# A change to a kernel

A Trainium2 kernel in raw Bass. Each change is traced through the code before it is run; then its result is given, and at the end why.

## The inputs

From the reference program:

~~~python
D_MODEL = 1024
BATCH = 1
SEQ = 256
DEPTH = 2
CTX_LEN = 256
GRID_W = 64
N_EVEN = (DEPTH + 1) // 2
N_ODD = DEPTH // 2
A_GROUPS = 4
A_GROUP_DIM = 128
A_WIDTH = A_GROUPS * A_GROUP_DIM
A_CHUNK = 128
B_HEADS = 4
B_HEAD_DIM = 128
B_WIDTH = B_HEADS * B_HEAD_DIM
B_CONV = 3
GDN_CHUNK = 64
AB_SPLITS = (A_WIDTH, 2 * A_WIDTH, 2 * A_WIDTH + 3 * B_WIDTH, 2 * A_WIDTH + 4 * B_WIDTH,
             2 * A_WIDTH + 4 * B_WIDTH + 2 * B_HEADS)
AB_IN = 2 * A_WIDTH + 4 * B_WIDTH + 4 * B_HEADS
AB_MIX = A_WIDTH + B_WIDTH
C_HEADS = 8
C_NOPE = 128
C_ROPE = 64
C_VDIM = 128
C_Q_LORA = 384
C_KV_LORA = 256
C_IN = C_Q_LORA + C_KV_LORA + C_ROPE
Q_BLOCK = 128
ROPE_THETA = 10000.0
D_FF = 2816
FFN_CONV = 3
EPS = 1e-6
DEPTH_2 = 1
HEAD_DIM = 64
MIX_WIDTH = D_MODEL
N_HEADS_A = (MIX_WIDTH // 2) // HEAD_DIM
N_HEADS_B = (MIX_WIDTH // 2) // HEAD_DIM
D_NOPE = HEAD_DIM
D_ROPE = HEAD_DIM // 2
KV_RANK = 2 * HEAD_DIM
V_DIM = HEAD_DIM
IDX_HEADS = 8
IDX_DIM = HEAD_DIM
TOPK_MAX = 256
def setup_inputs(seed=0):
    out = dict(first_inputs(seed))
    for name, value in second_inputs(seed + 1).items():
        if name != "x":
            out[name + "_2"] = value
    return out
def setup_inputs(seed=0):
    import zlib
    import numpy as np
    out = dict(_drawn_inputs(seed))
    spreads = {}
    factors = {'a_ln_g': 5.429,
     'a_ln_b': 7.828,
     'b_norm_g': 3.759,
     'mla_q_norm_g': 8.0,
     'mla_kv_norm_g': 4.925,
     'kv_norm_g_2': 8.0,
     'norm_cross_g_2': 8.0,
     'norm_mem_g_2': 8.0,
     'norm_mlp_g_2': 9.67,
     'norm_final_g_2': 7.434}
    for name, (base, spread) in spreads.items():
        noise = np.random.default_rng([zlib.crc32(name.encode()), seed]).standard_normal(out[name].shape)
        drawn = base * np.exp(spread * noise) if base else spread * noise
        out[name] = __import__('jax').numpy.asarray(drawn.astype(out[name].dtype))
    for name, factor in factors.items():
        out[name] = (out[name] * factor).astype(out[name].dtype)
    return out
~~~

## The kernel

This version passes the check below. Parts that the changes do not touch are left out, as marked.

~~~python
from contextlib import ExitStack
import concourse.bass as bass
from concourse import mybir
P = 128
D = 1024
KC = D // P
SEQ = 256
T2 = 2 * SEQ
D_FF = 2816
FC = D_FF // P
D_FF_2 = 4096
HEADS = 4
# ... lines 13 to 43 left out
B0, T0 = {}, {}
_b = _t = 0
for _name, _nb, _nt in STAGES:
    B0[_name], T0[_name] = _b, _t
# ... lines 48 to 50 left out
NORMS = [("n1_0", 8, T2), ("n2_0", 8, T2), ("n1_1", 8, T2), ("cq", 3, SEQ), ("ckv", 2, T2), ("mem", 8, SEQ), ("n2_1", 8, SEQ), ("final1", 8, SEQ),
         ("mix", 8, SEQ), ("kv2", 1, SEQ), ("cross", 8, SEQ), ("mlp", 8, SEQ), ("final2", 8, SEQ)]
NORM_I = {n: i for i, (n, _, _) in enumerate(NORMS)}
SPLIT = {"n1_0", "n2_0", "n1_1", "cq", "ckv", "n2_1", "mix", "cross", "mem", "mlp"}
MODULATED = {"n1_0": (0, 0), "n2_0": (0, 3), "n1_1": (1, 0), "n2_1": (1, 3)}
NORM_C0, NORM_S0 = {}, {}
_c = _s = 0
for _name, _nc, _ in NORMS:
# ... lines 59 to 65 stand in the diff
PAIRS = (A_ALL - A_FIRST) // 2
PAIR_OPS = (7, KC)
def tables():
# ... lines 69 to 105 left out
def lay_out(a):
# ... lines 107 to 116 left out
    def blocks(w, pad=0):
# ... lines 118 to 183 left out
DONE_BLOCK, DONE_TILE = {}, {}
def count_signals():
    n = 0
    for name, nb, nt in STAGES:
        b, t = B0[name], T0[name]
        if name in ("uq", "ukv_k"):
            per = 3 if name == "uq" else 2
# ... lines 191 to 213 left out
def two_blocks_kernel(nc, x_in, mem_in, a_head, a_stream, w_stream, cols, gdn_tables, late_tables, ident, ws_t, bs_row, ln_rows, w_uk, w_uv, out):
    F32, F32R = mybir.dt.float32, mybir.dt.float32r
    ALU, ACT, AX = mybir.AluOpType, mybir.ActivationFunctionType, mybir.AxisListType
    ds = bass.ds
    ctx = ExitStack()
    with ctx:
        base = -(-nc.sbuf_base // 64) * 64
        end = nc.sbuf_usable_end // 32 * 32
        cursor = [base]
        def place(name, shape, dt=F32):
            size = 4
            for s in shape[1:]:
                size *= s
            size = -(-size // 32) * 32
            t = nc.alloc_sbuf_tensor_at(name, shape, dt, offset=cursor[0])
            cursor[0] += size
            assert cursor[0] <= end, (name, cursor[0] - end)
            return t
# ... lines 232 to 236 left out
        X = place("x", [P, KC, T2])
        C = place("cols_sb", [P, NCOLS])
        MOD = place("mod", [P, 2, 6, KC, 2])
# ... lines 240 to 246 left out
        TMP = place("tmp", [P, KC, T2])
        after_tmp = cursor[0]
        HH = place("h_high", [P, KC, T2], F32R)
        HL = place("h_low", [P, KC, T2], F32R)
        zone = cursor[0]
        cursor[0] = after_tmp
        A16 = place("a_first", [P, A_FIRST, BLOCK])
        MR = place("mod_rows", [2, 4, 512])
        cursor[0] = tmp_at
# ... lines 256 to 262 stand in the diff
        ACC1 = place("mod_sums1", [P, 2, 2, 256])
        cursor[0] = tmp_at
        GA = place("gate_a", [40, T2])
# ... lines 266 to 269 left out
        cursor[0] = tmp_at
# ... lines 271 to 275 left out
        cursor[0] = decay_at
        VN = place("v_new", [P, 2, HEADS, P])
        cursor[0] = decay_at
        ONQ = place("out_squares", [P, HEADS, SEQ])
        cursor[0] = decay_at
# ... lines 281 to 283 left out
        cursor[0] = zone
# ... lines 285 to 297 left out
        cursor[0] = inverse_at
# ... lines 299 to 303 left out
        cursor[0] = after_tmp
        VB = place("v_beta", [P, 4, HEADS, P])
        KBG = place("k_beta_g", [P, 4, HEADS, P])
# ... lines 307 to 314 stand in the diff
        PROD1 = place("mod_products1", [P, 4, 256])
        cursor[0] = zone
        LTAB = place("late_tab", [P, NLATE])
        late = cursor[0]
# ... lines 319 to 328 left out
        cursor[0] = late
        AH1 = place("act_high1", [P, FC, SEQ], F32R)
        AL1 = place("act_low1", [P, FC, SEQ], F32R)
        cursor[0] = late
# ... lines 333 to 346 left out
        cursor[0] = late
        QC = place("cross_q", [P, 8, SEQ])
        cursor[0] = late
# ... lines 350 to 352 left out
        cursor[0] = a_ring_at
        WH2 = place("w_high2", [P, 2, BLOCK], F32R)
        cursor[0] = late_end
        WL2 = place("w_low2", [P, 2, BLOCK], F32R)
        cursor[0] = tmp_at
# ... lines 358 to 367 left out
        def lead(name):
            return 2 if B0[name] < B0["in1"] else 3
# ... lines 370 to 373 left out
        PL = [ctx.enter_context(nc.psum_tensor(f"proj{i}", [P, 512], F32)) for i in range(2)]
# ... lines 375 to 386 left out
        def sem(name):
            return ctx.enter_context(nc.semaphore(name))
        cols_in, x_ready, gdn_in, ws_in, late_in, uk_in, mem_ready, out_done = map(
            sem, ("cols_in", "x_ready", "gdn_in", "ws_in", "late_in", "uk_in", "mem_ready", "out_done"))
        a_first = [sem(f"a_first{i}") for i in range(4)]
        w_landed = [sem(f"w_landed{i}") for i in range(4)]
        a_landed = [sem(f"a_landed{i}") for i in range(2)]
        w_high, w_low, pe_done, tile_out, a_used = map(sem, ("w_high_ready", "w_low_ready", "pe_done", "tile_out", "a_used"))
        cond_ready, mod_ready, init, m_sum, m_rows, m_done = map(
# ... lines 396 to 402 stand in the diff
                 "gv_t gv_vb gv_k lv_ct lv_m lv_m1 lv_x lv_tu uw_ready u_out w_out s_init on_sq on_ss on_root on_std on_bc on_n on_y on_hi y_b "
                 "vt_t vt_out ln_mean ln_sq ln_std ln_r ln_n ln_g ln_v sp_s sp_y sp_hi y_a").split()
        G = {n: sem(n) for n in names}
        sc_w, sc_v, sc_s, sc_state = ([sem(f"{n}{d}") for d in range(2)] for n in ("scan_w", "scan_v", "scan_s", "scan_state"))
        names = ("rp_m rp_d at_s at_m at_p at_n at_t at_pt at_o at_hi at_y ol_out ol_o ix_l ix_r ix_a am_ready we_t we_ready ct_t ct_out "
                 "ql_m ql_out").split()
        A = {n: sem(n) for n in names}
        class Layer:
            def __init__(self, name, heads, key_tiles, per_group, a0, e0, masked, scale):
# ... lines 412 to 421 left out
        LAT = slice(SEQ, T2)
        CTX = slice(0, SEQ)
# ... lines 424 to 444 left out
        def _(pe):
# ... lines 446 to 452 left out
            def free_bank(t, off=0):
                pe.wait_ge(tile_out, t + 1 + off)
            def tile(n, t, x, width, off=0, ready=None):
# ... lines 456 to 462 left out
                last.then_inc(pe_done, 1)
            def h_ready(name):
                return lambda k: (n_lo, NORM_S0[name] + k + 1)
            def mod_pair(h, acc, b, at, off=0):
# ... lines 467 to 472 left out
                last.then_inc(m_done, 1)
# ... lines 474 to 505 left out
                tile(s, s, slice(0, T2), T2, 0, None if s else h_ready("n1_0"))
# ... lines 507 to 539 left out
            pe.wait_ge(mod_ready, 2)
# ... lines 541 to 547 left out
            pe.wait_ge(tile_out, 27)
# ... lines 549 to 703 left out
                    tile(B0["out0"] + s, T0["out0"] + s, slice(0, T2), T2, 2 * i)
            for s in (6, 7):
                tile(B0["out0"] + s, T0["out0"] + s, slice(0, T2), T2)
# ... lines 707 to 745 left out
            def project(name, x, width, ready=None, loops=2):
                with pe.Fori(0, loops) as i:
                    for s in range(4):
                        tile(B0[name] + s, T0[name] + s, x, width, 4 * i, ready if s == 0 else None)
# ... lines 750 to 758 left out
            def chunks(name, per, xh, xl, ready):
                done = -1
                for m in range(dict((s, n) for s, _, n in STAGES)[name]):
                    t = T0[name] + m
                    free_bank(t)
                    for k in range(per):
                        n, w = B0[name] + (m * per + k) // 8, slice((m * per + k) % 8 * P, ((m * per + k) % 8 + 1) * P)
                        if n != done:
                            weights(n)
                            done = n
# ... lines 769 to 793 left out
            def rotate(tiles, r0, some):
                for i in some:
                    x, t, which = tiles[i]
                    pe.wait_ge(tile_out, t + 3)
# ... lines 798 to 806 left out
            pe.wait_ge(tile_out, T0["out1"] + 2)
# ... lines 808 to 880 left out
            pe.wait_ge(tile_out, T0["out2"] + 2)
# ... lines 882 to 895 left out
            def dsa_out(h):
# ... lines 897 to 900 left out
                mm(PL[pair % 2][po:po + 64, 0:SEQ], WUV[:, h, :], OL[:, h % 2, :], start=True, stop=True).then_inc(A["ol_o"], 1)
# ... lines 902 to 915 left out
            pe.wait_ge(tile_out, T0["xo"] + 2)
# ... lines 917 to 930 left out
            def down2(i):
                for m in range(2):
                    t = T0["dn2"] + m
                    free_bank(t, 2 * i)
                    for k in range(32):
# ... lines 936 to 941 left out
                        if k % 8 == 7:
                            last.then_inc(pe_done, 1)
# ... lines 944 to 947 left out
        def _(sp):
# ... lines 949 to 999 left out
            for k in range(0, KC, 4):
                sp.wait_ge(n_xn, NORM_C0["final2"] + k + 4)
                sp.dma_start(out[:, k:k + 4, :], X[:, k:k + 4, LAT]).then_inc(out_done, 16)
            sp.wait_ge(out_done, 32)
        @block.gpsimd
        def _(pool):
            nc.gpsimd.memset(ONES[:], 1.0).then_inc(init, 1)
            for k in range(2):
                nc.gpsimd.memset(XP[:, k, :, 0:1], 0.0).then_inc(m_done, 1)
# ... lines 1009 to 1011 left out
            pool.wait_ge(mod_ready, 1)
            pool.dma_start(GTAB[:], gdn_tables).then_inc(gdn_in, 16)
            def mod_pair(h, acc, prod, off):
                n = 1 + PAIR_OPS[0] * h
                def summed(*operands):
                    nonlocal n
                    pool.wait_ge(m_acc[0], n + PAIR_OPS[0] * off)
                    nc.gpsimd.tensor_tensor(*operands, ALU.add).then_inc(m_acc[0], 1)
                    n += 1
                pool.wait_ge(m_done, h + 1 + off)
                o = acc[:, h % 2, 0, :]
                for half in range(2):
# ... lines 1024 to 1028 left out
                    nc.gpsimd.tensor_tensor(prod[:], w, vector.unsqueeze(2).to_broadcast([P, 4, 256]), ALU.mult).then_inc(m_acc[0], 1)
# ... lines 1030 to 1041 left out
            for st in range(2):
                for q in range(4):
# ... lines 1044 to 1049 left out
                    nc.gpsimd.tensor_tensor(q_decayed(st, q), QKV[:, 0:HEADS, tok], ER[:, z % 2, :, :], ALU.mult).then_inc(G["gb_q"], 1)
                for k, (lev, q) in enumerate(LEVELS):
# ... lines 1052 to 1059 left out
                    nc.gpsimd.tensor_tensor(CT[:, b, :, :], AT[:, q, :, :], mask, ALU.mult).then_inc(G["lv_ct"], 1)
# ... lines 1061 to 1064 left out
                    if st == 0 and k >= 20:
                        x = UV[:, 4:8, (k - 20) * P:(k - 19) * P]
                        pool.wait_ge(G["ln_g"], k - 19)
                        pool.wait_ge(ws_in, 48)
                        nc.gpsimd.tensor_tensor(x, x, LNR[:, 1, :, :], ALU.add).then_inc(G["ln_v"], 1)
            pool.wait_ge(n_lo, NORM_S0["n2_0"] + KC)
# ... lines 1071 to 1081 stand in the diff
        PJF = PJ[:].rearrange("p a b -> p (a b)")
        QCF = QC[:].rearrange("p a b -> p (a b)")
        QKVF = QKV[:].rearrange("p a b -> p (a b)")
        XF = X[:].rearrange("p a b -> p (a b)")
        MODF = MOD[:].rearrange("p a b c d -> p (a b c d)")
# ... lines 1087 to 1105 left out
        def _(act):
            f = nc.scalar.activation
            steps = [0]
            def link(ins):
                steps[0] += 1
                ins.then_inc(act_step, 1)
                act.wait_ge(act_step, steps[0])
            def split(n, off=0):
# ... lines 1114 to 1116 left out
                if n >= 2:
                    act.wait_ge(pe_done, DONE_BLOCK[slot_before(n)] + off)
                f(wh(n), RAW[:, n % 4, :], ACT.Copy).then_inc(w_high, 1)
            def done(t, off=0):
                act.wait_ge(pe_done, DONE_TILE[t] + off)
# ... lines 1122 to 1128 left out
            def square(name, k, ready):
                act.wait_ge(*ready)
                f(squares(name, k), norm_src(name, k), ACT.Square).then_inc(n_sq, 1)
            def norm_root(name):
# ... lines 1133 to 1136 left out
                for t in range(width // P):
                    last = f(STD[:, t:t + 1], SUMS[t][:, 0:1], ACT.Sqrt, scale=1.0 / features, bias=col("eps"))
                last.then_inc(n_root, 1)
            def norm_high(name, some=None):
                _, nch, width = NORMS[NORM_I[name]]
                if name not in SPLIT:
                    return
                for k in some or range(nch):
# ... lines 1145 to 1151 stand in the diff
                    else:
                        f(norm_dst(name, k, 0), TMP[:, k, 0:width], ACT.Copy).then_inc(n_hi, 1)
            def norm_end(name):
                norm_root(name)
                norm_high(name)
            def norm(name, ready):
                norm_start(name)
# ... lines 1159 to 1183 stand in the diff
                act.wait_ge(conv_done, cv + k + 1 + per * it)
                n = width // SEQ
                f(XP[:, k % 2, 0:n, 1:SEQ + 1], PL[t % 2][:, 0:width].rearrange("p (s t) -> p s t", s=n), ACT.Copy)
                f(C1[:, k % 2, 0:width], PL[t % 2][:, 0:width], ACT.Identity, scale=C[:, ds(taps + 3 * k + 1 + 3 * per * it, 1)]).then_inc(tile_out, 1)
# ... lines 1188 to 1196 left out
            for g in range(4):
                act.wait_ge(m_sum, g + 1)
                f(MR[0:2, g, :], MROWS[g][0:2, :], ACT.Copy).then_inc(m_rows, 1)
            for j in range(2):
                f(SM[:, j:j + 1], col("one"), ACT.Copy).then_inc(tile_out, 1)
# ... lines 1202 to 1204 left out
            with act.Fori(0, 2) as i:
                for s in range(4):
                    split(s + 2, 4 * i)
                    done(s, 4 * i)
                    f(UVF[:, ds(s * T2 + 4 * T2 * i, T2)], PL[s % 2][:], ACT.Gelu).then_inc(tile_out, 1)
            with act.Fori(0, 3) as i:
                for s in range(4):
# ... lines 1212 to 1214 left out
                    f(QKVF[:, ds(s * T2 + 4 * T2 * i, T2)], C1[:, s % 2, :], ACT.Silu).then_inc(silu_done, 1)
            act.wait_ge(silu_done, 12)
            for t in range(20, 24):
# ... lines 1218 to 1224 left out
                f(GATE[:, t - 20, :], PL[t % 2][:], ACT.Silu).then_inc(tile_out, 1)
# ... lines 1226 to 1232 left out
            f(SM[:, 2:3], col("one"), ACT.Copy).then_inc(tile_out, 1)
# ... lines 1234 to 1245 left out
            def spatial_gate(k):
                if k in (10, 12):
                    for t in (k - 10, k - 9):
                        act.wait_ge(G["vt_t"], t + 1)
                        f(UV[:, 4:8, t * P:(t + 1) * P], PL[t % 2][:].rearrange("p (a b) -> p a b", a=4), ACT.Copy, accum_out=SM[:, 50 + t:51 + t]).then_inc(G["vt_out"], 1)
# ... lines 1251 to 1256 left out
                if k == 16:
                    act.wait_ge(G["ln_sq"], 4)
                    f(SM[:, 58:62], SM[:, 58:62], ACT.Sqrt, scale=1.0 / 512, bias=col("eps")).then_inc(G["ln_std"], 1)
            def out_squares(st):
                f(ONQ[:], QKV[:, 8:12, st * SEQ:(st + 1) * SEQ], ACT.Square).then_inc(G["on_sq"], 1)
            def out_root(st):
                act.wait_ge(G["on_ss"], st + 1)
                f(SM[:, 64:72], PL[0][:, 0:8], ACT.Sqrt, scale=1.0 / P, bias=col("eps")).then_inc(G["on_root"], 1)
# ... lines 1265 to 1273 left out
            for st in range(2):
# ... lines 1275 to 1283 left out
                for k in range(4, 24):
# ... lines 1285 to 1287 left out
                    f(M1[:, k % 2, :, :], bank(k % 2, 4, P), ACT.Copy).then_inc(G["lv_m1"], 1)
                    values(st, k)
                    (first_outputs if st else spatial_gate)(k)
                for q in range(4):
                    act.wait_ge(G["uw_ready"], 4 * st + q + 1)
                    f(UU[:, q, :, :], bank(2 + 2 * (q % 2), 4, P), ACT.Copy).then_inc(G["u_out"], 1)
            for t in range(4):
                f(HH[:, 0:4, t * P:(t + 1) * P], UV[:, 0:4, t * P:(t + 1) * P], ACT.Copy).then_inc(G["sp_hi"], 1)
            act.wait_ge(G["on_y"], 1)
            f(HH[:, 4:8, CTX], QKV[:, 8:12, CTX], ACT.Copy).then_inc(G["on_hi"], 1)
            for d in range(2):
                act.wait_ge(sc_state[d], 8)
            out_squares(1)
# ... lines 1301 to 1308 stand in the diff
                ahf = ah[:].rearrange("p a b -> p (a b)")
                def more(s, i):
                    split(B0[name] + s + lead(name), 4 * i)
# ... lines 1312 to 1316 left out
                def high(p, i):
                    act.wait_ge(act_done, FC * layer + p + 1 + 2 * i)
                    f(ahf[:, ds(p * width + 2 * width * i, width)], A32[:, 0:width], ACT.Copy).then_inc(act_hi, 1)
# ... lines 1320 to 1340 left out
            def project(name, evac, loops=2):
                with act.Fori(0, loops) as i:
                    for s in range(4):
                        split(B0[name] + s + lead(name), 4 * i)
                        evac(s, i)
            def copy_to(name, flat, width):
                def evac(s, i):
                    done(T0[name] + s, 4 * i)
# ... lines 1349 to 1356 stand in the diff
                done(T0["in1"] + m)
                f(o, PL[(T0["in1"] + m) % 2][:, 0:o.shape[1]], ACT.Copy).then_inc(tile_out, 1)
            norm("cq", lambda k: (tile_out, T0["in1"] + k + 3))
            norm("ckv", lambda k: (tile_out, T0["in1"] + k + 6))
            def walk(name, place_of, beside=None):
                nb, nt = next((b, t) for s, b, t in STAGES if s == name)
                events = [(DONE_BLOCK[B0[name] + b], 0, b) for b in range(nb)] + [(DONE_TILE[T0[name] + t], 1, t) for t in range(nt)]
                for _, is_tile, j in sorted(events):
                    if is_tile:
                        o = place_of(j)
                        done(T0[name] + j)
                        f(o, PL[(T0[name] + j) % 2][:, 0:o.shape[1]], ACT.Copy).then_inc(tile_out, 1)
# ... lines 1369 to 1379 left out
            def attend(ly, out_bank, out_chunks):
                for a in range(ly.steps):
                    w = ly.kt * P
                    if a < ly.n:
# ... lines 1384 to 1388 left out
                        scale = 1.0 if ly.masked else ly.scale
                        if ly is DIL:
                            f(PB[:, r, 0:w], src, ACT.Exp, scale=scale, bias=SM[:, 20 + r:21 + r]).then_inc(A["at_p"], 1)
                        else:
                            f(PB[:, r, 0:w], src, ACT.Exp, scale=scale, bias=SM[:, 20 + r:21 + r], accum_out=SM[:, 24 + r:25 + r]).then_inc(A["at_p"], 1)
                    if 2 <= a < ly.n + 2:
# ... lines 1395 to 1398 left out
                        f(PT[:, p % 2, 0:ly.kt, :], BK[2 + p % 2][:, 0:w].rearrange("p (k q) -> p k q", k=ly.kt), ACT.Copy).then_inc(A["at_pt"], 1)
                    if ly is DSA and a >= 5 and a % 2 == 1 and (a - 5) // 2 < 8:
# ... lines 1401 to 1404 left out
                        f(OL[:, h % 2, :], BK[4 + h % 2][:, 0:SEQ], ACT.Copy).then_inc(A["ol_out"], 1)
                    if a >= ly.lag and (a - ly.lag) % ly.per == 0:
                        e = (a - ly.lag) // ly.per
                        if ly is DSA:
                            act.wait_ge(A["ol_o"], 2 * e + 2)
                        else:
# ... lines 1411 to 1419 stand in the diff
                split(B0["in2"] + m + lead("in2"))
                done(T0["in2"] + m)
                f(PJ[:, m, :], PL[(T0["in2"] + m) % 2][:, 0:SEQ], ACT.Copy).then_inc(tile_out, 1)
            walk("in2_v", lambda m: VBK[:, m, :])
            norm("kv2", lambda k: (tile_out, T0["in2"] + 9))
            for j in range(SIDE):
                if j < 8:
                    split(B0["xk"] + j + lead("xk"))
                    done(T0["xk"] + j)
                    f(KCR[:, j, :], PL[(T0["xk"] + j) % 2][:, 0:SEQ], ACT.Copy).then_inc(tile_out, 1)
                else:
                    split(B0["xv"] + j - 8 + lead("xv"))
                    if j % 4 == 3:
                        for m in (2 * (j // 12), 2 * (j // 12) + 1):
                            t = T0["xv"] + m
                            done(t)
                            f(VC[:, m % 2, m // 2 * 512:(m // 2 + 1) * 512], PL[t % 2][:], ACT.Copy).then_inc(tile_out, 1)
                if j == 2:
                    act.wait_ge(A["ct_t"], 1)
                    f(CTK[:], BK[5][:, 0:SEQ].rearrange("p (k c) -> p k c", k=2), ACT.Copy).then_inc(A["ct_out"], 1)
# ... lines 1440 to 1445 left out
                if j in LATENT_AT:
                    for h in (2 * (j - LATENT_AT[0]), 2 * (j - LATENT_AT[0]) + 1):
                        act.wait_ge(A["ql_m"], h + 1)
# ... lines 1449 to 1458 stand in the diff
                    split(B0["up2"] + s + lead("up2"), 4 * i)
                    t = T0["up2"] + s
                    done(t, 4 * i)
                    act.wait_ge(act_lo, 2 * FC + s - 1 + 4 * i)
# ... lines 1463 to 1469 stand in the diff
            steps = [0]
            def link(ins):
                steps[0] += 1
                ins.then_inc(dve_step, 1)
                dve.wait_ge(dve_step, steps[0])
            def low(n, off=0):
                if n >= NBLK:
                    return
                dve.wait_ge(w_high, n + 1 + off)
                v.tensor_tensor(wl(n), RAW[:, n % 4, :], wh(n), ALU.subtract).then_inc(w_low, 1)
            def modulation(b, first, n, at=0):
                bias = C[:, COL_AT["ada_b"] + first:COL_AT["ada_b"] + first + n].unsqueeze(2).to_broadcast([P, n, 2])
                o = MODF[:, 2 * first:2 * (first + n)].rearrange("p (m s) -> p m s", s=2)
                return v.tensor_tensor(o, BK[b][:, 2 * at:2 * (at + n)].rearrange("p (m s) -> p m s", s=2), bias, ALU.add)
            def gains(layer, which):
                at = COL_AT["norm1" if which == 0 else "norm2"] + KC * layer
                g = C[:, at:at + KC].unsqueeze(2).to_broadcast([P, KC, 2])
                return v.scalar_tensor_tensor(GM[:, layer, which, :, :], MOD[:, layer, 3 * which + 1, :, :], 1.0, g, ALU.add, ALU.mult)
# ... lines 1488 to 1492 left out
            def norm(name):
# ... lines 1494 to 1508 left out
                for k in range(nch):
                    src = norm_src(name, k)
                    o = TMP[:, k, 0:width] if name in SPLIT else src
                    if name in MODULATED:
                        for x, s in streams(name):
                            ins = v.scalar_tensor_tensor(o[:, x], src[:, x], GM[:, layer, part // 3, k, s:s + 1], BK[0][:, x], ALU.mult, ALU.mult)
                    else:
                        gain = {"cq": "mla_q", "ckv": "mla_kv"}.get(name, name)
                        ins = v.scalar_tensor_tensor(o, src, col(gain, k), BK[0][:, 0:width], ALU.mult, ALU.mult)
# ... lines 1518 to 1522 left out
            def conv(t, k, cv, taps, width, it=0, per=0):
                n = width // SEQ
                o = C1[:, k % 2, 0:width].rearrange("p (s t) -> p s t", s=n)
                dve.wait_ge(tile_out, t + 3 + per * it)
# ... lines 1527 to 1537 stand in the diff
            link(modulation(1, 0, A_FIRST))
            gains(0, 0).then_inc(mod_ready, 1)
            dve.wait_ge(mod_ready, 1)
            low(0)
            norm("n1_0")
            low(1)
            def mod_half(j, acc, off=0):
                h, half = j // 2, j % 2
                if half == 0:
                    dve.wait_ge(m_done, h + 1 + off)
                dve.wait_ge(a_landed[half], 16 * (h + 1) + 16 * off)
                o = acc[:, h % 2, 1, :]
                for k in range(4):
# ... lines 1551 to 1556 left out
                    else:
                        dve.wait_ge(m_acc[1], KC * h + n + KC * off)
                        ins = v.scalar_tensor_tensor(o, w, C[:, at:at + 1], o, ALU.mult, ALU.add)
# ... lines 1560 to 1564 left out
            with dve.Fori(0, 3) as i:
                for s in range(4):
                    low(8 + s + 2, 4 * i)
                    conv(8 + s, s, 0, COL_AT["bconv"], T2, i, 4)
                    mod_half(8 + s, ACC0, 2 * i)
            for t in range(20, 25):
                low(t + 2)
                if t < 2 * PAIRS_IN:
                    mod_half(t, ACC0)
# ... lines 1574 to 1582 stand in the diff
                dve.wait_ge(G["l2_bc"], j + 1)
                factor = BK[1 + j % 4][:]
                if j < 4:
                    ins = v.scalar_tensor_tensor(QKV[:, j, :], QKV[:, j, :], P ** -0.5, factor, ALU.mult, ALU.mult)
                else:
                    ins = v.tensor_tensor(QKV[:, j, :], QKV[:, j, :], factor, ALU.mult)
                ins.then_inc(G["l2_done"], 1)
            dve.wait_ge(G["g_in"], 1)
            link(v.scalar_tensor_tensor(GA[0:8, :], GA[0:8, :], 0.0, GB[0:8, :], ALU.max, ALU.add))
            v.tensor_scalar(GT[0:8, :], GA[0:8, :], SM[0:8, 4:5], -1.0, ALU.mult, ALU.mult).then_inc(G["g_soft"], 1)
# ... lines 1593 to 1612 left out
            def spatial_gate(k):
                if k == 13:
                    dve.wait_ge(G["vt_out"], 4)
                    v.tensor_scalar(SM[:, 54:58], SM[:, 50:54], -1.0 / 512, None, ALU.mult).then_inc(G["ln_mean"], 1)
# ... lines 1617 to 1621 left out
                if 18 <= k < 22:
                    t = k - 18
                    x = UV[:, 4:8, t * P:(t + 1) * P]
                    v.tensor_scalar(x, x, SM[:, 54 + t:55 + t], SM[:, 58 + t:59 + t], ALU.add, ALU.mult).then_inc(G["ln_n"], 1)
                    dve.wait_ge(G["ln_n"], t + 1)
                    v.tensor_tensor(x, x, LNR[:, 0, :, :], ALU.mult).then_inc(G["ln_g"], 1)
                if k >= 24:
# ... lines 1629 to 1631 left out
                    v.tensor_tensor(x, x, PL[t % 2][:].rearrange("p (a b) -> p a b", a=4), ALU.mult).then_inc(G["sp_y"], 1)
# ... lines 1633 to 1635 left out
            def out_norm(st):
                x = slice(st * SEQ, (st + 1) * SEQ)
                dve.wait_ge(G["on_bc"], st + 1)
                for p in range(2):
                    o = QKV[:, 8 + 2 * p:10 + 2 * p, x]
                    v.scalar_tensor_tensor(o, o, col("b_norm"), PL[p][:].rearrange("p (a b) -> p a b", a=2), ALU.mult, ALU.mult).then_inc(G["on_n"], 1)
                dve.wait_ge(G["on_n"], 2 * st + 2)
                v.tensor_tensor(QKV[:, 8:12, x], QKV[:, 8:12, x], GATE[:, :, x], ALU.mult).then_inc(G["on_y"], 1)
# ... lines 1644 to 1648 left out
            for st in range(2):
# ... lines 1650 to 1657 left out
                def triangles(q):
# ... lines 1659 to 1667 left out
                    v.tensor_tensor(AT[:, q, :, :], bank(2 + 2 * tl, 4, P), dt, ALU.mult).then_inc(G["gb_at"], 1)
# ... lines 1669 to 1719 left out
                dve.wait_ge(G["sp_hi"], t + 1)
                v.tensor_tensor(HL[:, 0:4, tok], UV[:, 0:4, tok], HH[:, 0:4, tok], ALU.subtract).then_inc(G["y_a"], 1)
            out_norm(1)
# ... lines 1723 to 1734 stand in the diff
                ahf, alf = ah[:].rearrange("p a b -> p (a b)"), al[:].rearrange("p a b -> p (a b)")
                def more(s, i):
                    low(B0[name] + s + lead(name), 4 * i)
                def outer_taps(s, i):
                    conv(T0[name] + s, s, cv, taps, width, i, 4)
                def gated(p, i):
                    dve.wait_ge(silu_done, 12 + FC * layer + p + 1 + 2 * i)
                    dve.wait_ge(conv_done, cv + 2 * p + 4 + 4 * i)
                    v.tensor_tensor(A32[:, 0:width], SG[:, 0:width], C1[:, 1, 0:width], ALU.mult).then_inc(act_done, 1)
# ... lines 1744 to 1769 left out
                with dve.Fori(1, FC // 2) as i:
                    step(i)
                low_part(1, FC // 2 - 1)
            def down(layer, width):
# ... lines 1774 to 1782 stand in the diff
                    return
                with dve.Fori(0, 2) as i:
# ... lines 1785 to 1806 stand in the diff
            norm("cq")
            norm("ckv")
            rest("uq")
            norm("mem")
            rest("ukv_k")
            def rotate(tiles, r0, some):
                for i in some:
# ... lines 1814 to 1818 left out
                    v.tensor_tensor(x, x, RT[:, i % 2, :], ALU.add).then_inc(A["rp_d"], 1)
            dve.wait_ge(late_in, 16)
            dve.wait_ge(n_lo, NORM_S0["mem"] + KC)
            rotate(ROPE1, 0, range(len(ROPE1)))
            rest("ukv_v")
            def attend(ly, out_bank, out_chunks, mask=None):
                for a in range(ly.steps):
                    w = ly.kt * P
                    if a < ly.n:
# ... lines 1828 to 1834 left out
                        v.tensor_scalar(SM[:, 20 + r:21 + r], SM[:, 16 + r:17 + r], -1.0 if ly.masked else -ly.scale, None, ALU.mult).then_inc(A["at_m"], 1)
                    if 1 <= a <= ly.n:
# ... lines 1837 to 1839 left out
                        if ly is DIL:
                            link(v.scalar_tensor_tensor(PB[:, r, 0:w], PB[:, r, 0:w], 1.0, ltab("dcnt", p % 2), ALU.mult, ALU.mult, accum_out=SM[:, 24 + r:25 + r]))
                        link(v.reciprocal(SM[:, 28 + r:29 + r], SM[:, 24 + r:25 + r]))
                        v.tensor_scalar(PB[:, r, 0:w], PB[:, r, 0:w], SM[:, 28 + r:29 + r], None, ALU.mult).then_inc(A["at_n"], 1)
                    if a >= ly.lag and (a - ly.lag) % ly.per == 0:
                        e = (a - ly.lag) // ly.per
# ... lines 1846 to 1858 stand in the diff
            norm("kv2")
            causal = LTAB[:, LATE_AT["causal"]:LATE_AT["causal"] + 2 * SEQ].rearrange("p (t k) -> p t k", t=2)
            for j in range(SIDE):
                low((B0["xk"] + j if j < 8 else B0["xv"] + j - 8) + lead("xk"))
                rotate(ROPE2, len(ROPE1), ROTATE_AT[j])
                if j == 2:
                    dve.wait_ge(A["we_t"], 1)
                    v.tensor_scalar(WE[:], BK[4][:, 0:16].rearrange("p (t h) -> p t h", t=2), 8 ** -0.5 * 64 ** -0.5, None, ALU.mult).then_inc(A["we_ready"], 1)
                    dve.wait_ge(A["we_ready"], 1)
                if j in INDEX_AT:
                    for c in range(4 * (j - INDEX_AT[0]), 4 * (j - INDEX_AT[0]) + 4):
# ... lines 1870 to 1875 left out
                        else:
                            ins = v.scalar_tensor_tensor(IX[:, qt, :], RL[:, c % 2, :], WE[:, qt, h:h + 1], IX[:, qt, :], ALU.mult, ALU.add)
# ... lines 1878 to 1897 left out
            with dve.Fori(0, 8) as i:
                for s in range(4):
                    low(B0["up2"] + s + lead("up2"), 4 * i)
                    dve.wait_ge(tile_out, T0["up2"] + s + 3 + 4 * i)
                    half = slice(s % 2 * SEQ, (s % 2 + 1) * SEQ)
                    v.tensor_tensor(A32[:, half], C1[:, s % 2, 0:SEQ], C1[:, s % 2, 0:SEQ], ALU.mult).then_inc(act_done, 1)
                    dve.wait_ge(act_done, 2 * FC + s + 1 + 4 * i)
                    dve.wait_ge(act_hi, 2 * FC + s + 1 + 4 * i)
                    o = ds(s * SEQ + 4 * SEQ * i, SEQ)
                    v.tensor_tensor(alf[:, o], A32[:, half], ahf[:, o], ALU.subtract).then_inc(act_lo, 1)
            with dve.Fori(0, 3) as i:
# ... lines 1909 to 1919 stand in the diff
    import concourse.bacc as bacc
    from concourse.bass_utils import run_bass_kernel_spmd
# ... lines 1922 to 1924 left out
    out = nc.dram_tensor("out", (P, KC, SEQ), mybir.dt.float32, kind="ExternalOutput").ap()
# ... lines 1926 to 1929 left out
~~~

## The check

Each version is built for the chip and then run in the instruction-level simulator with its race detector on. The run must end, and the outputs must be finite and agree with the reference within bounds. A version can fail by a data race, a semaphore race, a deadlock, NaN or inf, wrong values, a read of memory that it has not written, or a refusal by the build. The simulator fills memory that was never written with NaN and refuses most reads of bytes that still belong to an earlier tile.

## Change 1, to the kernel above

~~~diff
--- before.py
+++ after.py
@@ -59,7 +59,6 @@
     NORM_C0[_name], NORM_S0[_name] = _c, _s
     _c += _nc
     _s += _nc if _name in SPLIT else 0
-RES = {n: 8 * i for i, n in enumerate(["out0", "dn0", "out1", "dn1", "out2", "xo", "dn2"])}
 A_FIRST = 16
 A_ALL = 96
 PAIRS_IN, PAIRS_UP = 12, FC - 1
@@ -256,7 +255,6 @@
         C1 = place("conv_mid", [P, 2, T2])
         SG = place("silu_g", [P, T2])
         A32 = place("act", [P, T2])
-        TY = place("res", [P, 2, T2])
         cursor[0] = after_tmp
         SQN = place("squares_n1_1", [P, KC, T2])
         cursor[0] = tmp_at + 6 * T2 * 4
@@ -307,8 +305,6 @@
         KD = place("k_decay", [P, 4, HEADS, P])
         AT = place("a_t", [P, 4, HEADS, P])
         UU, WT = AT, TT
-        cursor[0] = zone
-        TYO = place("res_out0", [P, 2, T2])
         cursor[0] = zone
         AH0 = place("act_high0", [P, FC, T2], F32R)
         AL0 = place("act_low0", [P, FC, T2], F32R)
@@ -396,7 +392,6 @@
             sem, ("cond_ready", "mod_ready", "init", "m_sum", "m_rows", "m_done"))
         m_acc = [sem(f"m_acc_{engine}") for engine in ("gpsimd", "vector")]
         n_sq, n_ss, n_root, n_std, n_bc, n_xn, n_hi, n_lo = map(sem, ("n_sq", "n_ss", "n_root", "n_std", "n_bc", "n_xn", "n_hi", "n_lo"))
-        x_res = sem("x_res")
         conv_mid, conv_done, silu_done, act_done, act_hi, act_lo = map(sem, ("conv_mid", "conv_done", "silu_done", "act_done", "act_hi", "act_lo"))
         dve_step, act_step = sem("dve_step"), sem("act_step")
         names = ("l2_sq l2_ss l2_root l2_std l2_bc l2_done g_rows g_in g_soft g_tr g_tok g_cs g_cum g_exp g_be gb_r gb_d gb_e gb_at gb_q gb_k "
@@ -1071,11 +1066,11 @@
             with pool.Fori(0, (PAIRS - PAIRS_IN) // 2) as i:
                 for h in range(2):
                     mod_pair(PAIRS_IN + h, ACC1, PROD1, 2 * i)
-            pool.wait_ge(x_res, 2 + RES["dn0"] + 8)
+            pool.wait_ge(tile_out, T0["dn0"] + KC + 2)
             pool.dma_start(LTAB[:], late_tables).then_inc(late_in, 16)
             pool.wait_ge(n_xn, NORM_C0["n1_1"] + 8)
             pool.dma_start(X[:, :, CTX], mem_in).then_inc(mem_ready, 16)
-            pool.wait_ge(x_res, 2 + RES["dn1"] + 8)
+            pool.wait_ge(tile_out, T0["dn1"] + KC + 2)
             pool.dma_start(WUK[:], w_uk).then_inc(uk_in, 16)
             pool.dma_start(WUV[:], w_uv).then_inc(uk_in, 16)
         UVF = UV[:].rearrange("p a b -> p (a b)")
@@ -1145,7 +1140,7 @@
                     act.wait_ge(n_xn, NORM_C0[name] + k + 1)
                     if name in MODULATED:
                         layer, part = MODULATED[name]
-                        act.wait_ge(mod_ready, {"n1_0": 1, "n2_0": 2}.get(name, 4))
+                        act.wait_ge(mod_ready, {"n1_0": 1, "n2_0": 2}.get(name, 3))
                         for x, s in streams(name):
                             last = f(norm_dst(name, k, 0)[:, x], TMP[:, k, x], ACT.Identity, bias=MOD[:, layer, part, k, s:s + 1])
                         last.then_inc(n_hi, 1)
@@ -1159,25 +1154,14 @@
                 for k in range(NORMS[NORM_I[name]][1]):
                     square(name, k, ready(k))
                 norm_end(name)
-            def residual(name, m, gate, width):
-                t, y = T0[name] + m, TYO if name == "out0" else TY
-                done(t)
-                act.wait_ge(x_res, RES[name] + m + 1)
-                for x, s in ([(CTX, 0), (LAT, 1)] if width == T2 else [(CTX, 1)]):
-                    if gate is None:
-                        last = f(y[:, t % 2, x], PL[t % 2][:, x], ACT.Copy)
-                    else:
-                        last = f(y[:, t % 2, x], PL[t % 2][:, x], ACT.Identity, scale=MODF[:, (gate * KC + m) * 2 + s:(gate * KC + m) * 2 + s + 1])
-                last.then_inc(tile_out, 1)
-            def residuals(name, per, gate, width, then):
+            def residuals(name, per, then):
                 norm_start(then)
                 for m in range(KC):
+                    if m:
+                        square(then, m - 1, (tile_out, T0[name] + m + 2))
                     for k in range(per):
                         split(B0[name] + per * m + k + lead(name))
-                    residual(name, m, gate, width)
-                    if m:
-                        square(then, m - 1, (x_res, 2 + RES[name] + m))
-                square(then, KC - 1, (x_res, 2 + RES[name] + KC))
+                square(then, KC - 1, (tile_out, T0[name] + KC + 2))
                 norm_end(then)
             def conv_in(t, k, cv, taps, width, it=0, per=0):
                 act.wait_ge(pe_done, DONE_TILE[t] + per * it)
@@ -1301,8 +1285,7 @@
             out_root(1)
             act.wait_ge(G["on_y"], 2)
             f(HH[:, 4:8, LAT], QKV[:, 8:12, LAT], ACT.Copy).then_inc(G["on_hi"], 1)
-            act.wait_ge(mod_ready, 2)
-            residuals("out0", 1, 2, T2, "n2_0")
+            residuals("out0", 1, "n2_0")
             def up(layer, ah, width):
                 name = f"up{layer}"
                 cv, taps = 12 + 2 * FC * layer, COL_AT["fconv"] + 2 * FC * 3 * layer
@@ -1349,8 +1332,7 @@
                     f(flat[:, ds(s * width + 4 * width * i, width)], PL[(T0[name] + s) % 2][:, 0:width], ACT.Copy).then_inc(tile_out, 1)
                 return evac
             up(0, AH0, T2)
-            act.wait_ge(mod_ready, 3)
-            residuals("dn0", 3, 5, T2, "n1_1")
+            residuals("dn0", 3, "n1_1")
             split(B0["in1"] + 2)
             for m, o in enumerate([CQ[:, 0, :], CQ[:, 1, :], CQ[:, 2, :], CKV[:, 0, :], CKV[:, 1, :], KR[:]]):
                 split(B0["in1"] + m + lead("in1"))
@@ -1411,9 +1393,9 @@
                             act.wait_ge(A["at_o"], ly.a0 + ly.per * (e + 1))
                         f(out_chunks(HH, e), out_bank(e), ACT.Copy).then_inc(A["at_hi"], 1)
             attend(MLA, lambda e: BK[4 + e % 2][:, 0:SEQ], lambda h, e: h[:, e, LAT])
-            residuals("out1", 1, 8, SEQ, "n2_1")
+            residuals("out1", 1, "n2_1")
             up(1, AH1, SEQ)
-            residuals("dn1", 3, 11, SEQ, "final1")
+            residuals("dn1", 3, "final1")
             norm("mix", lambda k: (n_xn, NORM_C0["final1"] + k + 1))
             project("in2", copy_to("in2", PJF, SEQ), 5)
             for m in (20, 21):
@@ -1449,10 +1431,10 @@
                         f(QL[:, h, :], BK[2 + h % 2][:, 0:SEQ], ACT.Copy).then_inc(A["ql_out"], 1)
             attend(DSA, lambda e: PL[e % 2][:, 0:SEQ], lambda h, e: h[:, e, LAT])
             attend(DIL, lambda e: BK[4 + e % 2][:, 0:SEQ], lambda h, e: h[:, 4 + e, LAT])
-            residuals("out2", 1, None, SEQ, "cross")
+            residuals("out2", 1, "cross")
             project("xq", copy_to("xq", QCF, SEQ))
             attend(CRS, lambda e: BK[4 + e % 2][:, 0:512].rearrange("p (c q) -> p c q", c=2), lambda h, e: h[:, 2 * e:2 * e + 2, LAT])
-            residuals("xo", 1, None, SEQ, "mlp")
+            residuals("xo", 1, "mlp")
             AHF2 = AH2[:].rearrange("p a b -> p (a b)")
             with act.Fori(0, 8) as i:
                 for s in range(4):
@@ -1463,7 +1445,7 @@
                     f(C1[:, s % 2, 0:SEQ], PL[t % 2][:, 0:SEQ], ACT.Relu).then_inc(tile_out, 1)
                     act.wait_ge(tile_out, t + 3 + 4 * i)
                     f(AHF2[:, ds(s * SEQ + 4 * SEQ * i, SEQ)], C1[:, s % 2, 0:SEQ], ACT.Square).then_inc(act_hi, 1)
-            residuals("dn2", 4, None, SEQ, "final2")
+            residuals("dn2", 4, "final2")
         @block.vector
         def _(dve):
             v = nc.vector
@@ -1527,11 +1509,19 @@
                 v.scalar_tensor_tensor(o, XP[:, k % 2, 0:n, 0:SEQ], C[:, ds(taps + 3 * k + 3 * per * it, 1)], o, ALU.mult, ALU.add).then_inc(conv_mid, 1)
                 dve.wait_ge(conv_mid, cv + k + 1 + per * it)
                 v.scalar_tensor_tensor(o, XP[:, k % 2, 0:n, 2:SEQ + 2], C[:, ds(taps + 3 * k + 2 + 3 * per * it, 1)], o, ALU.mult, ALU.add).then_inc(conv_done, 1)
-            def add(name, m, width, it=0, per=0):
+            def add(name, m, gate, width, it=0, per=0):
                 t = T0[name] + m
-                dve.wait_ge(tile_out, t + 3 + per * it)
-                x = XF[:, ds(m * T2 + (T2 - width) + per * T2 * it, width)]
-                v.tensor_tensor(x, x, (TYO if name == "out0" else TY)[:, t % 2, 0:width], ALU.add).then_inc(x_res, 1)
+                blocks = DONE_TILE[T0[name] + 1] - DONE_TILE[T0[name]]
+                dve.wait_ge(pe_done, DONE_TILE[t] + blocks * per * it)
+                for x, s in ([(CTX, 0), (LAT, 1)] if width == T2 else [(LAT, 1)]):
+                    o = XF[:, ds(m * T2 + x.start + per * T2 * it, SEQ)]
+                    y = PL[t % 2][:, x if width == T2 else CTX]
+                    if gate is None:
+                        last = v.tensor_tensor(o, o, y, ALU.add)
+                    else:
+                        g = MODF[:, ds((gate * KC + m) * 2 + s + 2 * per * it, 1)]
+                        last = v.scalar_tensor_tensor(o, y, g, o, ALU.mult, ALU.add)
+                last.then_inc(tile_out, 1)
             norm_factor("n1_0")
             dve.wait_ge(cond_ready, 1)
             dve.wait_ge(a_used, A_FIRST)
@@ -1574,9 +1564,7 @@
             dve.wait_ge(G["l2_root"], 1)
             v.reciprocal(L2[:, 1, :], L2[:, 0, :]).then_inc(G["l2_std"], 1)
             dve.wait_ge(m_done, 2 + PAIRS_IN)
-            modulation(5, 16, 8).then_inc(x_res, 1)
-            modulation(5, 24, 16, 8).then_inc(x_res, 1)
-            dve.wait_ge(x_res, 2)
+            link(modulation(5, A_FIRST, 2 * PAIRS_IN))
             gains(0, 1).then_inc(mod_ready, 1)
             v.memset(GT[:], 0.0).then_inc(G["g_rows"], 1)
             for j in range(8):
@@ -1723,12 +1711,12 @@
             for st, x in enumerate((CTX, LAT)):
                 dve.wait_ge(G["on_hi"], st + 1)
                 v.tensor_tensor(HL[:, 4:8, x], QKV[:, 8:12, x], HH[:, 4:8, x], ALU.subtract).then_inc(G["y_b"], 1)
-            def project(name, width=None, loops=2):
+            def project(name, width=None, gate=None, loops=2):
                 with dve.Fori(0, loops) as i:
                     for s in range(4):
+                        if width:
+                            add(name, s, gate, width, i, 4)
                         low(B0[name] + s + lead(name), 4 * i)
-                        if width:
-                            add(name, s, width, i, 4)
             def up(layer, ah, al, width):
                 name = f"up{layer}"
                 cv, taps = 12 + 2 * FC * layer, COL_AT["fconv"] + 2 * FC * 3 * layer
@@ -1774,9 +1762,15 @@
                 name = f"dn{layer}"
                 if layer == 0:
                     for m in range(KC):
-                        for k in range(3):
-                            low(B0[name] + 3 * m + k + lead(name))
-                        add(name, m, width, 0, 4)
+                        if m == KC - 1:
+                            dve.wait_ge(m_done, 2 + PAIRS)
+                            link(modulation(1, A_FIRST + 2 * (PAIRS_IN + PAIRS_UP), 2 * (PAIRS - PAIRS_IN - PAIRS_UP)))
+                            gains(1, 0)
+                            gains(1, 1).then_inc(mod_ready, 1)
+                        low(B0[name] + 3 * m + lead(name))
+                        low(B0[name] + 3 * m + 1 + lead(name))
+                        add(name, m, 5, width)
+                        low(B0[name] + 3 * m + 2 + lead(name))
                         for j in range(2 * (PAIRS_IN + FC + m), 2 * (PAIRS_IN + FC + m) + 2):
                             if j < 2 * PAIRS:
                                 mod_half(j, ACC1)
@@ -1785,22 +1779,17 @@
                     for m in range(4):
                         for k in range(3):
                             low(B0[name] + 3 * m + k + lead(name), 12 * i)
-                        add(name, m, width, i, 4)
+                        add(name, m, 11, width, i, 4)
             def rest(name):
                 for b in range(next(n for s, n, _ in STAGES if s == name)):
                     low(B0[name] + b + lead(name))
-            project("out0", T2)
+            project("out0", T2, 2)
             norm("n2_0")
             up(0, AH0, AL0, T2)
             dve.wait_ge(m_done, 2 + PAIRS_IN + PAIRS_UP)
-            modulation(5, A_FIRST + 2 * PAIRS_IN, 2 * PAIRS_UP).then_inc(mod_ready, 1)
+            link(modulation(5, A_FIRST + 2 * PAIRS_IN, 2 * PAIRS_UP))
             down(0, T2)
-            dve.wait_ge(m_done, 2 + PAIRS)
             dve.wait_ge(mod_ready, 3)
-            link(modulation(1, A_FIRST + 2 * (PAIRS_IN + PAIRS_UP), 2 * (PAIRS - PAIRS_IN - PAIRS_UP)))
-            gains(1, 0)
-            gains(1, 1).then_inc(mod_ready, 1)
-            dve.wait_ge(mod_ready, 4)
             norm("n1_1")
             low(B0["in1"] + 2)
             rest("in1")
@@ -1846,13 +1835,13 @@
                         dve.wait_ge(A["at_hi"], ly.e0 + e + 1)
                         v.tensor_tensor(out_chunks(HL, e), out_bank(e), out_chunks(HH, e), ALU.subtract).then_inc(A["at_y"], 1)
             attend(MLA, lambda e: BK[4 + e % 2][:, 0:SEQ], lambda h, e: h[:, e, LAT])
-            project("out1", SEQ)
+            project("out1", SEQ, 8)
             norm("n2_1")
             up(1, AH1, AL1, SEQ)
             down(1, SEQ)
             norm("final1")
             norm("mix")
-            project("in2", None, 5)
+            project("in2", loops=5)
             low(B0["in2"] + 20 + lead("in2"))
             low(B0["in2"] + 21 + lead("in2"))
             rest("in2_v")
@@ -1909,11 +1898,11 @@
                 for m in range(2):
                     for k in range(4):
                         low(B0["dn2"] + 4 * m + k + lead("dn2"), 8 * i)
-                    add("dn2", m, SEQ, i, 2)
+                    add("dn2", m, None, SEQ, i, 2)
             for m in (6, 7):
                 for k in range(4):
                     low(B0["dn2"] + 4 * m + k + lead("dn2"))
-                add("dn2", m, SEQ)
+                add("dn2", m, None, SEQ)
             norm("final2")
 def kernel(**inputs):
     import numpy as np
~~~

### Trace

1. Hunks in diff order.
- `RES` is removed.
- SBUF tensors `TY` (after `A32`) and `TYO` (at `zone`) are removed.
- Semaphore `x_res` is removed.
- Pool's two waits move from `x_res` to `tile_out`, at T0["dn0"]+KC+2 and T0["dn1"]+KC+2.
- ACT's `norm_high` waits `mod_ready` 3 instead of 4.
- ACT's `residual` is deleted. `residuals` now waits `tile_out` and squares chunk m-1 before the splits of m.
- ACT drops its waits on `mod_ready` 2 and 3, and the `residuals` calls are shortened.
- DVE's `add` reads `PL[t % 2]`, scales by `MODF`, adds into `X` and increments `tile_out`.
- The modulation for chunks 16..39 becomes one linked instruction.
- `project` gains `gate` and puts `add` before `low`.
- `down(0)` moves the last modulation and gains to m=7 and places one `low` after `add`.
- Call sites gain gates 2, 5, 8, 11 or None.

2. Space. `TYO` sat between two `cursor[0] = zone` lines, and `TY` was followed by `cursor[0] = after_tmp`. No later tensor shifts, and nothing grows.

3. `add` operands. Gated form: `v.scalar_tensor_tensor(o, y, g, o, ALU.mult, ALU.add)`. `y` is PSUM, `o` is SBUF and `g` is a [P,1] SBUF column. The Trainium skill's PSUM page allows VectorE at most one tensor input from PSUM, and here there is exactly one. The output is fp32 in SBUF. The ungated `tensor_tensor(o, o, y)` also has one. A dynamic `ds(...,1)` scalar is already used by `conv`. Legal.

4. Indices. `out0`, s=1, i=1: m is 5, so X starts at 512+x.start+4·512 = 2560+x.start, which is chunk 5. The gate column is (2·8+1)·2+s+8 = (2·8+5)·2+s, correct. For width SEQ the pair is `(LAT, 1)`: X offset +256, with `y` taken from PL columns 0:256, where a 256-wide tile lies. `dn1`: the wait grows by 3·4·it = 12 per trip. `dn2`: 4·2 = 8. `out*`: 4. These agree with the `low` offsets 12*i, 8*i and 4*i. All correct.

5. Who writes the gates? 96 chunks; the first 16 come from `modulation(1, 0, A_FIRST)`. PAIRS=40, PAIRS_IN=12, PAIRS_UP=21. `link(modulation(5, 16, 24))` writes 16..39, holding gate 2 (16..23) and parts 3 and 4. It merges the old (16, 8 at 0) and (24, 16 at 8), with the same columns. `link(modulation(5, 40, 42))` writes 40..81, holding gate 5 (40..47) and gate 8 (64..71). The last link writes 82..95, holding gate 11 (88..95). Each `link` makes DVE wait on completion before later use. `gains(1, 1)` reads chunks 80..87, split over the last two links, and follows both.

6. `mod_ready` counts: `gains(0,0)` gives 1, `gains(0,1)` gives 2, `gains(1,1)` gives 3. ACT needs 1, 2 and otherwise 3. DVE's `dve.wait_ge(mod_ready, 3)` after `down(0)` matches. ACT's bias reads of parts 0 and 3 of layer 1 (48..55, 72..79) were linked before 3 can arrive. `gains(1,0)` has no increment, but `gains(1,1)` follows it and its signal is awaited before GM is read. PE shows only `wait_ge(mod_ready, 2)`.

7. `tile_out` values. ACT's two early SM copies give 2, so tile t evacuated means t+3. Square m-1 waits T0+m+2 = T0+(m-1)+3, and the last waits T0+8+2 = T0+7+3. Pool's values equal tile 7 evacuated. PE's `free_bank(t)` waits t+1, which is tile t-2 gone. The DVE read of the bank is complete at that increment, so PE cannot overwrite or collide with it.

8. Two engines now increment `tile_out`. Can DVE's first residual increment overtake ACT's last one? Before `out0` DVE waits `on_hi`, given by ACT after its SM[:,2:3] copy. Before `dn0`/`dn1` DVE's conversion consumed ACT's `conv_in` increments. Before `out1`, `out2` and `xo` it waits `at_hi`, produced by ACT after its evacuations. Before `dn2` it waits `tile_out` and `act_hi`. The other way, ACT's next evacuation follows `norm_end`, after ACT waited for tile 7's increment. Ordered both ways.

9. Deadlock in `project`? `out0` has lead 2: lows 0 and 1 precede add(0), and PE tile 0 needs block 0. ACT at m=1 does square(0), waiting add(0), then split(3). DVE at s=1 does add(1), needing block 1 only, then low(3). Tile 2 needs low(2), issued after add(0). At m=7: add(7), then low(9), whose split follows square(6). No cycle.

10. `dn0`: before add(m), lows reach 3m+3 and PE tile m needs 3m+2. Split 3m+4 comes at ACT's trip m, and its low is after add(m). With lead 2, ACT's trip m needs only add(m-1). In `dn1`, lead 3, low 3m+5 needs a split whose slot depends on PE blocks of tile m at latest, and tile m does not need add(m). In `dn2` low 4m+6 is similar. Closed as far as `slot_before`, which is not printed, goes.

11. The new wait `dve.wait_ge(m_done, 2 + PAIRS)` at m=7 precedes low(23). PE tile 7 uses blocks 21..23, so if PE summed pair 39 only after tile 7, this would be a cycle. DVE does pair 34+m at trip m, so pair 39 (halves 78, 79) is finished at m=5. Pool's loop depends on `m_done`, on `a_landed` and on its own steps. PE sums 21 pairs by the end of `up0` (through 32) against DVE's 22, a lag of one. Seven remain, 33..39, fitting trips 0..6 and so ending before tile 7. PE's `dn0` loop is left out, so this rests on the counts. Tile 6 needs lows 18..20 and add(4), all issued by then.

12. BK[1] is read by `modulation(1, 82, 14)` after all pairs are summed, and earlier than before. The read of BK[5] stays where it was, and linking it precedes every `dn0` add. Norm sums that start on squares come after an add, so that read gains no new overlap.

13. Earlier squares: square(0) may now run before tile 1 finishes. It needs X chunk 0, published by `tile_out`. Its target may overlap the `tmp` region: C1, SG and A32 were last read by DVE before its add, and `TY` no longer exists there. SQN overlays HH, whose `up0` reads finished before `dn0`.

14. Pool's LTAB load over AH0 waits for tile 7's evacuation, hence after every `dn0` matmul. The X context overwrite still waits `n_xn` of n1_1. `project("in2", loops=5)` fits the new signature. No printed use of `x_res`, `RES`, `TY` or `TYO` survives.

15. Forecast: a pass. The riskiest new item is the `m_done` wait at m=7, closed by the pair counts of step 11 rather than by a printed PE line. The riskiest access, DVE's PSUM read, is closed by `pe.wait_ge(tile_out, t + 1 + off)`. Residual danger: a deadlock if PE sums pair 39 after tile 7.

Verdict before the run: it passes the check (chance of passing: 83 in 100).

### Result

The version passed the check.

## Why change 1 passed

A near version deadlocked:

~~~text
DeadlockException: Deadlock detected!
simulate(): machine quiescent with 17 timeline(s) still parked — deadlock:
  core 0 I-12112: parked on SemWait { wait: SyncWait { sync_type: semaphore, id: 118, ant_name: Some("w_high_ready"), wait_mode: sem_ge_imm, wait_value: Some(216), wait_reg: None }, receive_overhead_ns: 7 }
  core 0 I-13192: parked on SemWait { wait: SyncWait { sync_type: semaphore, id: 96, ant_name: Some("barrier_Pool_Activation_PE_DVE_SP_gather"), wait_mode: sem_ge_imm, wait_value: Some(4), wait_reg: None }, receive_overhead_ns: 8 }
[cut]
~~~

From that version to this one:

~~~diff
--- before.py
+++ after.py
@@ -1712,6 +1712,6 @@
                 dve.wait_ge(G["on_hi"], st + 1)
                 v.tensor_tensor(HL[:, 4:8, x], QKV[:, 8:12, x], HH[:, 4:8, x], ALU.subtract).then_inc(G["y_b"], 1)
-            def project(name, width=None, gate=None):
-                with dve.Fori(0, 2) as i:
+            def project(name, width=None, gate=None, loops=2):
+                with dve.Fori(0, loops) as i:
                     for s in range(4):
                         if width:
@@ -1842,5 +1842,5 @@
             norm("final1")
             norm("mix")
-            project("in2", None, 5)
+            project("in2", loops=5)
             low(B0["in2"] + 20 + lead("in2"))
             low(B0["in2"] + 21 + lead("in2"))
~~~

The place that could most easily have broken is the reused helper. The new `project` takes `gate` third, while `in2` needs a trip count of 5. The line that keeps it right is `with dve.Fori(0, loops) as i:`, called with `project("in2", loops=5)`. DVE then issues 20 lows, matching ACT's `project("in2", copy_to("in2", PJF, SEQ), 5)`.

In the near version the loop was `Fori(0, 2)` and the call `project("in2", None, 5)`. The 5 landed in `gate`, which goes unread because `width` is None. With lead 3, DVE split lows only for blocks B0+3 to B0+10, then ran `low(B0["in2"] + 20 + lead("in2"))`, which waits for `w_high` at B0+24. PE lacks the low part from B0+11 on, so tile 11 never ends. ACT stops at `done` for tile 11, with splits at most through B0+14, so `w_high` is at most B0+15.

The message shows a wait for `w_high_ready` at 216. It is likely this one, which would put B0 of `in2` at 192; `STAGES` is not printed. The rule comes from the code: each stage's lows must equal its splits and, up to the shift by `lead`, the weight blocks that its tiles use.

The new residual path holds too: `dve.wait_ge(pe_done, ...)` orders the PSUM read, and `pe.wait_ge(tile_out, t + 1 + off)` orders the bank's reuse.

The trace in hindsight. The forecast was right. Step 14 met the deciding line, `project("in2", loops=5)` "fits the new signature", but gave it only half a line and did not count the 20 lows against ACT's 20 splits. Steps 4, 7 and 9 carry the new residual order, and their numbers recount.



Step 11 rested on PE's left-out `dn0` loop: "fitting trips 0..6" was a guess from pair counts. Step 10 rested on the unprinted `slot_before`. The pass settles both in the simulator: pair 39 is summed without needing `low(23)`, and the slot reuse closes no cycle. It settles nothing about a chip.

To carry over. When a helper shared by several stages gains a parameter, bind every call's positional arguments to the new signature. Then count that stage's trips on each engine: DVE's lows must match ACT's splits and, up to the shift by `lead`, the blocks PE consumes.
